# A change to a kernel

A Trainium2 kernel in Tile for eight cores. Each change is traced through the code before it is run; then its result is given, and at the end why.

## The inputs

From the reference program:

~~~python
D_MODEL = 1024
BATCH = 1
SEQ = 256
DEPTH = 2
CTX_LEN = 256
GRID_W = 64
N_MIXERS = 2
N_HEADS = 8
HEAD_DIM = 64
V_DIM = 2 * HEAD_DIM
QK_WIDTH = N_HEADS * 2 * HEAD_DIM
V_WIDTH = N_HEADS * V_DIM
ROPE_THETA = 10000.0
ROPE_PAIRS = HEAD_DIM // 4
N_FOURIER_GROUPS = 4
FOURIER_GROUP = D_MODEL // N_FOURIER_GROUPS
D_FF = 2816
N_MOD = 9
Q_BLOCK = 128
EPS = 1e-6
N_ATTN_LAYERS = (DEPTH + N_MIXERS - 1) // N_MIXERS
N_FOURIER_LAYERS = DEPTH // N_MIXERS
kernel_name = "hybrid_diffattn_fnet_macaron_dit_block"
_drawn_inputs = setup_float32
def setup_float32(seed: int = 0) -> dict:
    key = jax.random.key(0)
    ks = jax.random.split(key, 24)
    nrm = jax.random.normal
    f32 = jnp.float32
    NA, NF = N_ATTN_LAYERS, N_FOURIER_LAYERS
    return {
        "x": nrm(ks[0], (BATCH, SEQ, D_MODEL), f32),
        "c": nrm(ks[1], (BATCH, D_MODEL), f32),
        "ctx": nrm(ks[2], (BATCH, CTX_LEN, D_MODEL), f32),
        "c_ctx": nrm(ks[3], (D_MODEL,), f32),
        "norm_g": 1.0 + 0.05 * nrm(ks[4], (DEPTH, 3, D_MODEL), f32),
        "w_mod": 0.5 * nrm(ks[5], (DEPTH, D_MODEL, N_MOD * D_MODEL), f32) * D_MODEL ** -0.5,
        "b_mod": 0.01 * nrm(ks[6], (DEPTH, N_MOD * D_MODEL), f32),
        "ffn1_w_gu": nrm(ks[7], (DEPTH, D_MODEL, 2 * D_FF), f32) * D_MODEL ** -0.5,
        "ffn1_w_d": nrm(ks[8], (DEPTH, D_FF, D_MODEL), f32) * D_FF ** -0.5,
        "ffn2_w_gu": nrm(ks[9], (DEPTH, D_MODEL, 2 * D_FF), f32) * D_MODEL ** -0.5,
        "ffn2_w_d": nrm(ks[10], (DEPTH, D_FF, D_MODEL), f32) * D_FF ** -0.5,
        "attn_w_qkv": nrm(ks[11], (NA, D_MODEL, 2 * QK_WIDTH + V_WIDTH), f32) * D_MODEL ** -0.5,
        "attn_w_o": nrm(ks[12], (NA, V_WIDTH, D_MODEL), f32) * V_WIDTH ** -0.5,
        "attn_q_g": 1.0 + 0.05 * nrm(ks[13], (NA, HEAD_DIM), f32),
        "attn_k_g": 1.0 + 0.05 * nrm(ks[14], (NA, HEAD_DIM), f32),
        "attn_lam_q1": 0.1 * nrm(ks[15], (NA, HEAD_DIM), f32),
        "attn_lam_k1": 0.1 * nrm(ks[16], (NA, HEAD_DIM), f32),
        "attn_lam_q2": 0.1 * nrm(ks[17], (NA, HEAD_DIM), f32),
        "attn_lam_k2": 0.1 * nrm(ks[18], (NA, HEAD_DIM), f32),
        "attn_sub_g": 1.0 + 0.05 * nrm(ks[19], (NA, V_DIM), f32),
        "fourier_w": nrm(ks[20], (NF, D_MODEL, D_MODEL), f32) * D_MODEL ** -0.5,
    }
def setup_float32(seed=0):
    import zlib
    import numpy as np
    out = dict(_drawn_inputs(seed))
    spreads = {}
    factors = {'norm_g': 2.694,
     'b_mod': 3.318,
     'attn_q_g': 8.0,
     'attn_k_g': 8.0,
     'attn_lam_q1': 6.559,
     'attn_lam_k1': 8.0,
     'attn_lam_q2': 6.974,
     'attn_lam_k2': 8.0,
     'attn_sub_g': 4.837}
    for name, (base, spread) in spreads.items():
        noise = np.random.default_rng([zlib.crc32(name.encode()), seed]).standard_normal(out[name].shape)
        drawn = base * np.exp(spread * noise) if base else spread * noise
        out[name] = __import__('jax').numpy.asarray(drawn.astype(out[name].dtype))
    for name, factor in factors.items():
        out[name] = (out[name] * factor).astype(out[name].dtype)
    return out
def setup_inputs():
    return {k: jnp.asarray(v).astype(jnp.bfloat16) for k, v in setup_float32(0).items()}
~~~

## The kernel

This version passes the check below.

~~~python
import math
import numpy as np
import ml_dtypes
import concourse.bass as bass
from concourse import mybir
A8 = ("core_a", "core_b", "hbm")
ALU = mybir.AluOpType
AF = mybir.ActivationFunctionType
AX = mybir.AxisListType
F32, F16, BF, I32 = mybir.dt.float32, mybir.dt.float16, mybir.dt.bfloat16, mybir.dt.int32
GRP = [list(range(8))]
FF = 352
MT = ((0, 128), (128, 128), (256, 96))
def input_shard_spec():
    return {
        "c": (None, A8),
        "c_ctx": (A8,),
        "w_mod": (None, A8, None),
        "ffn1_w_d": (None, A8, None),
        "ffn2_w_d": (None, A8, None),
        "attn_w_o": (None, A8, None),
        "fourier_w": (None, None, A8),
    }
def _consts():
    n = np.arange(256)
    ang = 2 * np.pi * np.outer(n, n) / 256
    C = (np.cos(ang) / 16).reshape(2, 128, 256).transpose(1, 0, 2).reshape(128, 512)
    S = (np.sin(ang) / 16).reshape(2, 128, 256).transpose(1, 0, 2).reshape(128, 512)
    ident = np.eye(128)
    perm = np.zeros((128, 128))
    for p in range(128):
        perm[p ^ 16, p] = 1.0
    k16 = np.concatenate([ident, perm, C, S, -S], axis=1).astype(np.float16)
    blk = np.kron(np.eye(2), np.ones((64, 64))) / 64
    kbf = np.concatenate([ident, blk, np.full((128, 128), 1 / 1024), np.full((128, 128), 1 / 128)], axis=1)
    kbf = kbf.astype(ml_dtypes.bfloat16)
    rows = np.repeat(np.arange(4, dtype=np.float32), 64)
    cols = np.tile(np.arange(64, dtype=np.float32), 4)
    inv = (10000.0 ** (-(np.arange(16, dtype=np.float32) / 16))).astype(np.float32)
    a = np.concatenate([rows[:, None] * inv, cols[:, None] * inv], axis=-1).reshape(256, 2, 16)
    cos, sin = np.cos(a), np.sin(a)
    ct = np.zeros((128, 256), np.float32)
    st = np.zeros((128, 256), np.float32)
    for p in range(128):
        ax, hh, i = (p // 32) % 2, (p // 16) % 2, p % 16
        ct[p] = cos[:, ax, i]
        st[p] = sin[:, ax, i] * (-1.0 if hh == 0 else 1.0)
    kf = np.concatenate([ct, st], axis=1).astype(np.float32)
    return k16, kbf, kf
def kernel(tc, ins, outs):
    nc = tc.nc
    V, S, P, T, Y = nc.vector, nc.scalar, nc.gpsimd, nc.tensor, nc.sync
    ET = mybir.EngineType
    NOSYNC = mybir.DependencyInfo(mybir.DependencyClass.NoSync, mybir.DependencyReason.DATA)
    SYNC = mybir.DependencyInfo(mybir.DependencyClass.Sync, mybir.DependencyReason.DATA)
    c16, cbf, cf = _consts()
    d16, dbf, dfl = nc.inline_tensor(c16, name="k16"), nc.inline_tensor(cbf, name="kbf"), nc.inline_tensor(cf, name="kfl")
    pid = Y.partition_id()
    with tc.sbuf_pool(name="sb", bufs=1) as sb, tc.sbuf_pool(name="wk", bufs=2) as wk, tc.psum_pool(name="ps", bufs=1) as ps, tc.manual_schedule(engines={ET.PE, ET.Activation, ET.DVE, ET.SP, ET.Pool}):
        def bank(tag, bufs, dt=F32):
            return ps.tile([128, 512] if dt == F32 else [128, 1024], dt, tag=tag, bufs=bufs, name=tag)
        def gu_bank(dt=F32):
            return bank("gu", 3, dt)
        def dn_bank(dt=F32):
            return bank("dn", 3, dt)
        def sm_bank(dt=F32):
            return bank("sm", 2, dt)
        MW = {"m0": 32, "m1": 64, "m2": 24, "m3": 72}
        order = []
        loads = []
        paced = [False]
        def ld(out, in_, after=None):
            i = Y.dma_start(out=out, in_=in_)
            if paced[0]:
                tc.add_manual_dep(i.ins, loads[-2].ins.name, SYNC, reason="pace")
            if after is not None:
                tc.add_manual_dep(i.ins, after.ins.name, SYNC, reason="pace")
            loads.append(i)
            return i
        craw = sb.tile([128, 2], BF, name="craw")
        wm0 = sb.tile([128, 9216], BF, tag="wm", name="wm0")
        k16 = sb.tile([128, 1792], F16, name="k16s")
        kbf = sb.tile([128, 512], BF, name="kbfs")
        kfl = sb.tile([128, 512], F32, name="kfls")
        id16, perm16 = k16[:, 0:128], k16[:, 128:256]
        idbf, blk64, on1024, on128 = kbf[:, 0:128], kbf[:, 128:256], kbf[:, 256:384], kbf[:, 384:512]
        xt = [wk.tile([128, 1024], BF, tag="rv", bufs=4, name=f"xt{g}") for g in range(4)]
        xo = sb.tile([64, 1024], BF, name="xo")
        bm = sb.tile([72, 2, 128], BF, name="bm")
        ng = sb.tile([48, 128], BF, name="ng")
        tok = [ins["ctx"][0][0:128, :], ins["ctx"][0][128:256, :], ins["x"][0][0:128, :], ins["x"][0][128:256, :]]
        wgu, wd = {}, {}
        def ld_gu(l, f, parts=1):
            w = sb.tile([128, 8, 2, FF], BF, name=f"wgu{l}{f}")
            wgu[l, f] = w
            n = 8 // parts
            out = []
            for j in range(2):
                src = ins[f"ffn{f}_w_gu"][l][:, bass.ds(pid * FF + j * 2816, FF)].rearrange("(k p) f -> p k f", p=128)
                for q in range(parts):
                    out.append(lambda o=w[:, q * n:(q + 1) * n, j, :], s=src[:, q * n:(q + 1) * n, :], **kw: ld(o, s, **kw))
            return out
        def ld_d(l, f):
            w = sb.tile([128, 3, 1024], BF, name=f"wd{l}{f}")
            ld(w[:, 0:2, :], ins[f"ffn{f}_w_d"][l][0:256, :].rearrange("(k p) f -> p k f", p=128))
            ld(w[0:96, 2, :], ins[f"ffn{f}_w_d"][l][256:352, :])
            wd[l, f] = w
        S.dma_start(out=craw[:, 0:1], in_=ins["c"][0].rearrange("(p o) -> p o", o=1))
        S.dma_start(out=craw[:, 1:2], in_=ins["c_ctx"].rearrange("(p o) -> p o", o=1))
        ld(xt[0][:], tok[0])
        ld(k16[:, 0:256], d16[:, 0:256])
        ld(wm0[:, 0:2048], ins["w_mod"][0][:, 0:2048])
        ld(kbf[:], dbf[:, :])
        ld(ng[:], ins["norm_g"].rearrange("l j (a p) -> (l j a) p", p=128))
        ld(bm[:], ins["b_mod"].rearrange("l (b p) -> b l p", p=128))
        ld(xt[1][:], tok[1])
        gu01 = ld_gu(0, 1, 2)
        gu01[0]()
        eps = sb.tile([128, 1], F32, name="eps")
        V.memset(eps[:], 1e-6)
        mhalf = sb.tile([128, 1], F32, name="mhalf")
        V.memset(mhalf[:], -0.5)
        ones1 = sb.tile([1, 128], F32, name="ones1")
        V.memset(ones1[:], 1.0)
        wz = sb.tile([128, 128], F16, name="wz")
        V.memset(wz[:], 0.0)
        def warm(n, tile):
            for _ in range(n):
                T.matmul(tile[:, 0:128], lhsT=wz[:], rhs=wz[:], start=True, stop=True)
        def rsqrt(out, v, w, name):
            t = wk.tile([128, w], F32, tag=f"rs_t{w}", name=name + "t")
            u = wk.tile([128, w], F32, tag=f"rs_u{w}", name=name + "u")
            V.tensor_scalar(out.bitcast(I32), v.bitcast(I32), -0.5, float(0x5F1FFFF9), ALU.mult, ALU.add)
            yield
            V.tensor_tensor(t[:], out, out, ALU.mult)
            yield
            V.scalar_tensor_tensor(u[:], t[:], -0.703952253, v, ALU.mult, ALU.mult)
            yield
            V.scalar_tensor_tensor(out, u[:], 0.703952253 * 2.38924456, out, ALU.add, ALU.mult)
            yield
            V.tensor_tensor(t[:], out, out, ALU.mult)
            yield
            V.scalar_tensor_tensor(u[:], t[:], -0.5, v, ALU.mult, ALU.mult)
            yield
            V.scalar_tensor_tensor(out, u[:], 1.5, out, ALU.add, ALU.mult)
        def run(*gens):
            gens = list(gens)
            while gens:
                for g in list(gens):
                    if next(g, StopIteration) is StopIteration:
                        gens.remove(g)
        def late(g, n):
            for _ in range(n):
                yield
            yield from g
        opened = []
        def out_tile(kind):
            c = kind[0]
            if c == "p":
                return wk.tile([128, 8, 128], F16, tag="rv", bufs=4, name="rv")
            if c == "h":
                return wk.tile([128, 8, 8, 16], F16, tag="hall", bufs=4, name="hall")
            if c == "r":
                return wk.tile([128, 8, 16], F32, tag="rb", bufs=4, name="rb")
            if c == "m":
                return sb.tile([128, 8, MW[kind]], F32, name="mr" + kind)
            if c == "f":
                return sb.tile([128, 8, 2, 16], F16, name="fr")
            return wk.tile([128, 1024], BF, tag="xr", name="oall")
        def view(kind, t):
            if kind[0] == "h":
                return t[:].rearrange("p r a t -> p r (a t)")
            if kind[0] == "f":
                return t[:].rearrange("p a h t -> p a (h t)")
            return t[:]
        def open_next():
            if not order or opened:
                return
            kind = order.pop(0)
            t = out_tile(kind)
            o = view(kind, t)
            cm = tc.collective(replica_groups=GRP, shared_outs=[o], sems=1, stream=kind)
            opened.append((kind, t, o, cm, cm.__enter__()))
        def exchange(kind, in_):
            print("ORD", kind, flush=True)
            order.append(kind)
            open_next()
            k2, t, o, cm, cc = opened.pop()
            assert k2 == kind, (k2, kind)
            c = kind[0]
            pat = dict(rearrange="R p S f -> S p R f") if c in "pf" else dict(repeat="R p f -> S (R p) f" if c == "o" else "R p f -> S p R f")
            inc = cc.remote_dma_broadcast_einops(o, in_, remote_sem=cc.sems[0], **pat)
            cc.wait_inc(cc.sems[0], inc, acquire=[o])
            cm.__exit__(None, None, None)
            open_next()
            return t
        wms = [wm0]
        cs = sb.tile([128, 2], F16, name="cs")
        S.activation(cs[:], craw[:], AF.Silu)
        cop = {}
        def mods_partial(l, b0, b1, nv, name, stream):
            n = b1 - b0
            pm = sm_bank()
            for b in range(b0, b1):
                T.matmul(pm[:, (b - b0) * nv:(b - b0 + 1) * nv], lhsT=wms[l][:, b * 128:(b + 1) * 128], rhs=cs[:, 0:nv], start=True, stop=True)
            mine = sb.tile([128, n * nv], F32, name=name + "p")
            cop[name] = V.tensor_copy(mine[:], pm[:, 0:n * nv])
            return exchange(stream, mine[:])
        bt = sb.tile([128, 2, 72], F32, name="bt")
        gt = sb.tile([128, 2, 3, 8], F32, name="gt")
        md = {(0, 0): sb.tile([128, 9, 8], F32, name="md00"), (0, 1): sb.tile([128, 9, 8], F32, name="md01"), (1, 0): sb.tile([128, 9, 8], F32, name="md10")}
        md16 = {}
        coef = {}
        def mods_finish(l, every, b0, b1, nv):
            n = b1 - b0
            tot = sb.tile([128, n * nv], F32, name=f"mt{l}{b0}")
            V.tensor_reduce(tot[:], every[:].rearrange("p r f -> p f r"), AX.X, ALU.add)
            for v in reversed(range(nv)):
                V.tensor_tensor(md[l, v][:].rearrange("p k a -> p (k a)")[:, b0:b1], tot[:].rearrange("p (n v) -> p n v", v=nv)[:, :, v], bt[:, l, b0:b1], ALU.add)
        def mod_ab(l, v, j):
            a = sb.tile([128, 8], F32, name=f"ca{l}{v}{j}")
            V.scalar_tensor_tensor(a[:], md[l, v][:, 3 * j + 1, :], 1.0, gt[:, l, j, :], ALU.add, ALU.mult)
            coef[l, v, j] = (a, md[l, v][:, 3 * j, :])
        def mod_b16(l, j, vs):
            t = sb.tile([128, 8, len(vs)], F16, name=f"sh{l}{j}")
            for i, v in enumerate(vs):
                V.tensor_scalar(t[:, :, i], md[l, v][:, 3 * j, :], 16.0 if (l, j) == (1, 1) else 1.0, None, ALU.mult)
            md16[l, j] = t
        def mod_gate(l, v, j):
            if j == 1:
                coef[l, v, "g", j] = md[l, v][:, 5, :]
            else:
                g = sb.tile([128, 8], F32, name=f"cg{l}{v}{j}")
                V.tensor_scalar(g[:], md[l, v][:, 3 * j + 2, :], 8.0, None, ALU.mult)
                coef[l, v, "g", j] = g[:]
        ss = [sb.tile([128, 1], F32, name=f"ss{g}") for g in range(4)]
        r0 = [sb.tile([128, 1], F32, name=f"r0{g}") for g in range(4)]
        xT = {}
        def stat(g, eng):
            junk = wk.tile([128, 1024], F16, tag="junk", name="junk")
            if eng is S:
                S.activation(junk[:], xt[g][:], AF.Square, scale=1 / 32, accum_out=ss[g][:])
            else:
                V.scalar_tensor_tensor(junk[:], xt[g][:], 1 / 1024, xt[g][:], ALU.mult, ALU.mult, accum_out=ss[g][:])
            if g == 0:
                V.tensor_scalar(ss[g][:], ss[g][:], 1e-6, None, ALU.add)
                run(rsqrt(r0[g][:], ss[g][:], 1, "r0n"))
            else:
                P.tensor_scalar(ss[g][:], ss[g][:], 1e-6, None, ALU.add)
                P.tensor_tensor(r0[g][:], ss[g][:], mhalf[:], ALU.pow)
        def xnorm(g, split=False):
            xr = wk.tile([128, 1024], F16, tag="xr", name="xr")
            V.tensor_scalar(xr[:], xt[g][:], r0[g][:], None, ALU.mult)
            pxs = [dn_bank(F16), dn_bank(F16)] if split else [dn_bank(F16)] * 2
            for a in range(8):
                T.transpose(pxs[a // 4][:, a * 128:(a + 1) * 128], xr[:, a * 128:(a + 1) * 128], id16)
            xT[g] = pxs
        h0 = [wk.tile([128, 8, 8, 16], F16, tag="hall", bufs=4, name=f"h0{g}").rearrange("p r a t -> p (r a t)").rearrange("p (a q) -> p a q", a=8) for g in range(4)]
        def h0_evac(g, eng):
            a_, b_ = coef[0, 1 if g < 2 else 0, 0]
            for a in KO:
                src = xT[g][a // 4][:, a * 128:(a + 1) * 128]
                if eng is V or (eng is None and a < 4):
                    V.tensor_scalar(h0[g][:, a, :], src, a_[:, a:a + 1], b_[:, a:a + 1], ALU.mult, ALU.add)
                else:
                    S.activation(h0[g][:, a, :], src, AF.Identity, bias=b_[:, a:a + 1], scale=a_[:, a:a + 1])
        KO = (0, 4, 1, 5, 2, 6, 3, 7)
        wp = gu_bank()
        warm(30, wp)
        stat(0, V)
        m00 = mods_partial(0, 0, 16, 2, "m00", "m0")
        xnorm(0, True)
        pb = sm_bank(BF)
        T.transpose(pb[:, 144:192], ng[:], idbf[0:48, 0:48])
        for l in range(2):
            T.transpose(pb[:, l * 72:(l + 1) * 72], bm[:, l, :], idbf[0:72, 0:72])
        V.tensor_copy(gt[:].rearrange("p l j a -> p (l j a)"), pb[:, 144:192])
        V.tensor_copy(bt[:].rearrange("p l b -> p (l b)"), pb[:, 0:144])
        stat(1, S)
        gu01[1](after=cop["m00"])
        gu01[2]()
        gu01[3]()
        ld(xt[2][:], tok[2])
        ld(wm0[:, 2048:4096], ins["w_mod"][0][:, 2048:4096])
        ld(wm0[:, 4096:6144], ins["w_mod"][0][:, 4096:6144])
        ld(xt[3][:], tok[3])
        ld_d(0, 1)
        for g in range(4):
            ld(xo[g * 16:(g + 1) * 16, :], (ins["ctx"][0] if g < 2 else ins["x"][0])[bass.ds(pid * 16 + (g % 2) * 128, 16), :])
        wq = sb.tile([128, 8, 3, 128], BF, name="wq")
        def loads_2(after):
          for j in (1, 2, 0):
            ld(wq[:, :, j, :], ins["attn_w_qkv"][0][:, bass.ds(pid * 128 + j * 1024, 128)].rearrange("(k p) f -> p k f", p=128), after=after if j == 1 else None)
          for j_, nm in enumerate(("attn_q_g", "attn_k_g")):
            for hf in range(2):
                Y.dma_start(out=qkg[hf * 64:(hf + 1) * 64, j_:j_ + 1], in_=ins[nm][0].rearrange("(p o) -> p o", o=1))
          ld(kfl[:], dfl[:, :])
          ld(wm0[:, 6144:9216], ins["w_mod"][0][:, 6144:9216])
          Y.dma_start(out=sg[:], in_=ins["attn_sub_g"][0].rearrange("(p o) -> p o", o=1))
          for j_, nm in enumerate(("attn_lam_q1", "attn_lam_k1", "attn_lam_q2", "attn_lam_k2")):
            Y.dma_start(out=lamv[:, j_, :], in_=ins[nm][:, :])
          ld(wo[:], ins["attn_w_o"][0])
          paced[0] = True
        qkg = sb.tile([128, 2], BF, name="qkg")
        sg = sb.tile([128, 1], BF, name="sg")
        lamv = sb.tile([1, 4, 64], BF, name="lamv")
        wo = sb.tile([128, 1024], BF, name="wo")
        def late_loads(after):
            gu = ld_gu(0, 2, 2)
            gu[0](after=after)
            for i in gu[1:]:
                i()
            ld_d(0, 2)
            ld(k16[:, 256:1792], d16[:, 256:1792])
            ld(wf[:], ins["fourier_w"][0].rearrange("(g k p) f -> p g k f", g=4, p=128))
            wm1 = sb.tile([128, 9216], BF, tag="wm", name="wm1")
            wms.append(wm1)
            for j in range(6):
                ld(wm1[:, j * 1536:(j + 1) * 1536], ins["w_mod"][1][:, j * 1536:(j + 1) * 1536])
            for i in ld_gu(1, 1, 2):
                i()
            ld_d(1, 1)
            for i in ld_gu(1, 2, 2):
                i()
            ld_d(1, 2)
        wf = sb.tile([128, 4, 2, 128], BF, name="wf")
        warm(20, wp)
        mods_finish(0, m00, 0, 16, 2)
        mod_ab(0, 1, 0)
        h0_evac(0, None)
        xnorm(1)
        mod_ab(0, 0, 0)
        h0_evac(1, V)
        def gu_tile(act, mi, rhs, l, f, rb=None):
            m0, mw = MT[mi]
            pg = gu_bank()
            for j in range(2):
                for i, k in enumerate(KO):
                    T.matmul(pg[0:mw, j * 128:(j + 1) * 128], lhsT=wgu[l, f][:, k, j, m0:m0 + mw], rhs=rhs(k), start=(i == 0), stop=(i == 7))
            sl = wk.tile([128, 128], F32, tag="sl", bufs=3, name="sl")
            if rb is None:
                S.activation(sl[0:mw, :], pg[0:mw, 0:128], AF.Silu)
                V.scalar_tensor_tensor(act[0:mw, mi, :], pg[0:mw, 128:256], 0.0625, sl[0:mw, :], ALU.mult, ALU.mult)
            else:
                r, bg = rb
                gr = wk.tile([128, 2, 128], F32, tag="gr", bufs=3, name="gr")
                V.tensor_tensor(gr[0:mw, 0, :], pg[0:mw, 0:128], r[0:mw], ALU.mult)
                S.activation(sl[0:mw, :], gr[0:mw, 0, :], AF.Silu, bias=bg[0:mw, mi:mi + 1])
                V.scalar_tensor_tensor(gr[0:mw, 1, :], pg[0:mw, 128:256], 0.0625, r[0:mw], ALU.mult, ALU.mult)
                return lambda: V.scalar_tensor_tensor(act[0:mw, mi, :], gr[0:mw, 1, :], bg[0:mw, 3 + mi:4 + mi], sl[0:mw, :], ALU.add, ALU.mult)
        def ffn_gu(rhs, l, f, rb=None, between=()):
            act = wk.tile([128, 3, 128], F16, tag="act", bufs=3, name="act")
            between = list(between)
            pend = None
            for mi in range(3):
                p2 = gu_tile(act, mi, rhs, l, f, rb)
                if pend is not None:
                    pend()
                pend = p2
                if between:
                    b = between.pop(0)
                    if b is not None:
                        b()
            if pend is not None:
                pend()
            return act
        def ffn_bias(l, f, j):
            pm = sm_bank()
            for jj in range(2):
                for mi, (m0, mw) in enumerate(MT):
                    c = jj * 3 + mi
                    for k in range(8):
                        T.matmul(pm[0:mw, c:c + 1], lhsT=wgu[l, f][:, k, jj, m0:m0 + mw], rhs=md16[l, j][:, k, :], start=(k == 0), stop=(k == 7))
            t = sb.tile([128, 6], F32, name=f"gb{l}{f}")
            for c0, c1, mw in ((0, 2, 128), (2, 3, 96), (3, 5, 128), (5, 6, 96)):
                V.tensor_scalar(t[0:mw, c0:c1], pm[0:mw, c0:c1], 1.0 if c0 < 3 else 0.0625, None, ALU.mult)
            return t
        def down(act, w, kts, gate, stream, mid=None):
            part = wk.tile([128, 8, 8, 16], F16, tag="part", bufs=3, name="part")
            pds = [dn_bank(), dn_bank()]
            n = len(kts)
            early = [(h, i) for h in range(2) for i in range(n - 1)]
            for h, i in early + [(0, n - 1), (1, n - 1)]:
                mi, mw = kts[i]
                if i == n - 1 and h == 0 and mid is not None:
                    mid()
                for q in range(4):
                    T.matmul(pds[h][:, q * 128:(q + 1) * 128], lhsT=w(mi, mw, h * 4 + q), rhs=act(mi, mw), start=(i == 0 and q == 0), stop=(i == n - 1 and q == 3))
            for a in range(4):
                S.activation(part[:, :, a, :], pds[0][:, a * 128:(a + 1) * 128].rearrange("p (s t) -> p s t", s=8), AF.Identity, scale=gate[:, a:a + 1])
            V.tensor_tensor(part[:].rearrange("p s a t -> p a s t")[:, 4:8], pds[1][:].rearrange("p (a s t) -> p a s t", a=4, s=8), gate[:, 4:8, None, None].to_broadcast([128, 4, 8, 16]), ALU.mult)
            return exchange("p" + stream, part[:].rearrange("p s a t -> p s (a t)"))
        def ffn_down(act, l, f, gate, stream, mid=None):
            return down(lambda mi, mw: act[0:mw, mi, :], lambda mi, mw, a: wd[l, f][0:mw, mi, a * 128:(a + 1) * 128], [(i, m[1]) for i, m in enumerate(MT)], gate, stream, mid)
        def resid_sum(rv, xr):
            psu = sm_bank()
            for r in range(8):
                T.matmul(psu[:, 0:128], lhsT=id16, rhs=rv[:, r, :], start=(r == 0), stop=(r == 7))
            return V.tensor_tensor(xr[:].rearrange("p a t -> p (a t)"), xr[:].rearrange("p a t -> p (a t)"), psu[:, 0:128], ALU.add)
        def norm_send(xr, a_, stream):
            xa = wk.tile([128, 8, 16], F16, tag="xa", bufs=3, name="xa")
            V.tensor_tensor(xa[:], xr[:], a_[:, :, None].to_broadcast([128, 8, 16]), ALU.mult)
            sq = wk.tile([128, 8, 16], BF, tag="sq", bufs=3, name="sq")
            S.activation(sq[:], xr[:], AF.Square)
            h = exchange("h" + stream, xa[:].rearrange("p a t -> p (a t)"))
            return h, sq
        def norm_rms(sq, stream, out, lnexp):
            pm = sm_bank()
            for a in range(8):
                T.matmul(pm[:, 0:16], lhsT=on1024, rhs=sq[:, a, :], start=(a == 0), stop=(a == 7))
            rr = wk.tile([128, 16], F32, tag="rr", bufs=3, name="rr")
            if lnexp:
                S.activation(rr[:], pm[:, 0:16], AF.Ln, bias=eps[:])
                last["rr"] = S.activation(rr[:], rr[:], AF.Exp, scale=-0.5)
                rb = exchange("r" + stream, rr[:])
                out.append(rb[:].rearrange("p r t -> p (r t)"))
                return
            yield
            vv = wk.tile([128, 16], F32, tag="vv", bufs=3, name="vv")
            V.tensor_scalar(vv[:], pm[:, 0:16], 1e-6, None, ALU.add)
            yield from rsqrt(rr[:], vv[:], 16, "nr")
            rb = exchange("r" + stream, rr[:])
            out.append(rb[:].rearrange("p r t -> p (r t)"))
        st = ("0", "1")
        acts = [None] * 4
        hA, rA, sqs = [None] * 4, [None] * 4, [None] * 4
        def n1(g, j, l=0):
            v = 1 if g < 2 else 0
            resid_sum(rvs[g], xres[g])
            hA[g], sqs[g] = norm_send(xres[g], coef[l, v, j][0], st[g % 2])
        last = {}
        def n2g(g):
            o = []
            yield from norm_rms(sqs[g], st[g % 2], o, False)
            rA[g] = o[0]
        def n2(g, lnexp=False):
            o = []
            run(norm_rms(sqs[g], st[g % 2], o, lnexp))
            rA[g] = o[0]
        rvs = [None] * 4
        xres = []
        def own_rows():
            po = sm_bank(BF)
            for a in range(8):
                T.transpose(po[:, a * 64:(a + 1) * 64], xo[:, a * 128:(a + 1) * 128], idbf[0:64, 0:64])
            for g in range(4):
                t = sb.tile([128, 8, 16], F32, name=f"xres{g}")
                V.tensor_copy(t[:], po[:, 0:512].rearrange("p (a q) -> p a q", a=8)[:, :, g * 16:(g + 1) * 16])
                xres.append(t)
        mm = {}
        def m01_send():
            mm["01"] = mods_partial(0, 16, 48, 2, "m01", "m1")
        stat(2, S)
        acts[0] = ffn_gu(lambda k: h0[0][:, k, :], 0, 1)
        xnorm(2)
        acts[1] = ffn_gu(lambda k: h0[1][:, k, :], 0, 1, between=(lambda: (h0_evac(2, V), m01_send(), loads_2(cop["m01"])), lambda: stat(3, S), None))
        xnorm(3)
        acts[2] = ffn_gu(lambda k: h0[2][:, k, :], 0, 1, between=(lambda: h0_evac(3, S), None, own_rows))
        mods_finish(0, mm["01"], 16, 48, 2)
        for v in (1, 0):
            mod_gate(0, v, 0)
            mod_ab(0, v, 1)
        mod_gate(0, 0, 1)
        mod_b16(0, 1, (0, 1))
        rvs[0] = ffn_down(acts[0], 0, 1, coef[0, 1, "g", 0], st[0])
        acts[3] = ffn_gu(lambda k: h0[3][:, k, :], 0, 1)
        S.preload_act_table_set("natural_log_exp_and_others")
        rvs[1] = ffn_down(acts[1], 0, 1, coef[0, 1, "g", 0], st[1])
        n1(0, 1)
        gf = sb.tile([128, 2, 2], F32, name="gf")
        qkg16 = sb.tile([128, 2], F16, name="qkg16")
        V.tensor_copy(qkg16[:], qkg[:])
        pgx = sm_bank()
        T.matmul(pgx[:, 0:2], lhsT=id16, rhs=qkg16[:], start=True, stop=True)
        T.matmul(pgx[:, 2:4], lhsT=perm16, rhs=qkg16[:], start=True, stop=True)
        V.tensor_copy(gf[:].rearrange("p s j -> p (s j)"), pgx[:, 0:4])
        V.tensor_scalar(gf[:, :, 0], gf[:, :, 0], 0.125, None, ALU.mult)
        ctab = sb.tile([128, 2, 2, 256], F32, name="ctab")
        for s in range(2):
            for j in range(2):
                V.tensor_scalar(ctab[:, s, j, :], kfl[:, s * 256:(s + 1) * 256], gf[:, s, j:j + 1], None, ALU.mult)
        rvs[2] = ffn_down(acts[2], 0, 1, coef[0, 0, "g", 0], st[0], lambda: n2(0, True))
        n1(1, 1)
        rvs[3] = ffn_down(acts[3], 0, 1, coef[0, 0, "g", 0], st[1], lambda: n2(1, True))
        m02 = mods_partial(0, 48, 72, 1, "m02", "m2")
        gb = {}
        qb_ = sb.tile([128, 3, 2], F32, name="qkvb")
        pm = sm_bank()
        for j in range(3):
            for k in range(8):
                T.matmul(pm[:, j * 2:j * 2 + 2], lhsT=wq[:, k, j, :], rhs=md16[0, 1][:, k, :], start=(k == 0), stop=(k == 7))
        V.tensor_copy(qb_[:].rearrange("p j v -> p (j v)"), pm[:, 0:6])
        lp = sb.tile([1, 2, 64], F32, name="lp")
        V.tensor_tensor(lp[:], lamv[:, 0::2, :], lamv[:, 1::2, :], ALU.mult)
        ls = sb.tile([1, 2], F32, name="ls")
        V.tensor_reduce(ls[:], lp[:], AX.X, ALU.add)
        le = sb.tile([1, 2], F32, name="le")
        S.activation(le[:], ls[:], AF.Exp)
        nl = sb.tile([1, 1], F32, name="nl")
        V.scalar_tensor_tensor(nl[:], le[:, 1:2], -0.2, le[:, 0:1], ALU.add, ALU.subtract)
        sgs = sb.tile([128, 1], F32, name="sgs")
        V.tensor_scalar(sgs[:], sg[:], 0.8, None, ALU.mult)
        qk = sb.tile([128, 2, 256], F16, name="qk")
        kc = sb.tile([128, 256], F16, name="kc")
        vtok = sb.tile([128, 4, 128], F16, name="vtok")
        def proj(g):
            pk = dn_bank()
            js = (1, 2) if g < 2 else (0, 1, 2)
            for j in js:
                for k in range(8):
                    T.matmul(pk[:, j * 128:(j + 1) * 128], lhsT=wq[:, k, j, :], rhs=hA[g][:, :, k, :], start=(k == 0), stop=(k == 7))
            return pk
        def qkv(g, pk):
            v = 1 if g < 2 else 0
            n0 = 1 if g < 2 else 0
            nn = 2 - n0
            t0 = (g % 2) * 128
            W = nn * 128
            raw = wk.tile([128, 3, 128], F32, tag="raw", name="raw")
            V.tensor_tensor(raw[:, n0:3, :], pk[:, n0 * 128:384].rearrange("p (j t) -> p j t", t=128), rA[g][:, None, :].to_broadcast([128, 3 - n0, 128]), ALU.mult)
            yield
            r16 = wk.tile([128, 2, 128], F16, tag="r16", name="r16")
            sq = wk.tile([128, 2, 128], BF, tag="hsq", name="hsq")
            for j in range(n0, 2):
                S.activation(sq[:, j, :], raw[:, j, :], AF.Square, bias=qb_[:, j, v:v + 1])
            V.tensor_tensor(r16[:, n0:2, :], raw[:, n0:2, :], qb_[:, n0:2, v:v + 1].to_broadcast([128, nn, 128]), ALU.add)
            if g >= 2:
                psw = gu_bank()
                T.matmul(psw[:, 0:256], lhsT=perm16, rhs=r16[:].rearrange("p j t -> p (j t)"), start=True, stop=True)
            pm = sm_bank()
            T.matmul(pm[:, 0:W], lhsT=blk64, rhs=sq[:, n0:2, :].rearrange("p j t -> p (j t)"), start=True, stop=True)
            yield
            r = wk.tile([128, 2, 128], F32, tag="hr", name="hr")
            rf = r[:, n0:2, :].rearrange("p j t -> p (j t)")
            S.activation(rf, pm[:, 0:W], AF.Ln, bias=eps[:])
            S.activation(rf, rf, AF.Exp, scale=-0.5)
            if g >= 2:
                m1 = wk.tile([128, 2, 128], F32, tag="m1", name="m1")
                m2 = wk.tile([128, 2, 128], F32, tag="m2", name="m2")
                V.tensor_tensor(m1[:], r16[:], ctab[:, 0, :, t0:t0 + 128], ALU.mult)
                V.tensor_tensor(m2[:], psw[:, 0:256].rearrange("p (j t) -> p j t", j=2), ctab[:, 1, :, t0:t0 + 128], ALU.mult)
                V.tensor_tensor(m1[:], m1[:], m2[:], ALU.add)
                V.tensor_tensor(qk[:, :, t0:t0 + 128], m1[:], r[:], ALU.mult)
            else:
                V.scalar_tensor_tensor(kc[:, t0:t0 + 128], r16[:, 1, :], gf[:, 0, 1:2], r[:, 1, :], ALU.mult, ALU.mult)
            yield
            vT = wk.tile([128, 128], F16, tag="vT", name="vT")
            S.activation(vT[:], raw[:, 2, :], AF.Identity, bias=qb_[:, 2, v:v + 1])
            pv = sm_bank(F16)
            T.transpose(pv[:, 0:128], vT[:], id16)
            S.copy(vtok[:, g, :], pv[:, 0:128])
        n1(2, 1)
        pks = [proj(0)]
        n2(2, True)
        n1(3, 1)
        pks.append(proj(1))
        n2(3, True)
        late_loads(last["rr"])
        pks.append(proj(2))
        run(qkv(0, pks[0]), late(qkv(1, pks[1]), 1))
        pks.append(proj(3))
        run(qkv(2, pks[2]), late(qkv(3, pks[3]), 1))
        pnl = sm_bank()
        T.matmul(pnl[:, 0:1], lhsT=ones1[:], rhs=nl[:], start=True, stop=True)
        nlam = sb.tile([128, 1], F32, name="nlam")
        V.tensor_copy(nlam[:], pnl[:, 0:1])
        es, rz = {}, {}
        def scores(qb, c):
            pS = gu_bank()
            q_ = qk[c * 64:(c + 1) * 64, 0, qb * 128:(qb + 1) * 128]
            T.matmul(pS[:, 0:256], lhsT=q_, rhs=kc[c * 64:(c + 1) * 64, :], start=True, stop=True)
            T.matmul(pS[:, 256:512], lhsT=q_, rhs=qk[c * 64:(c + 1) * 64, 1, :], start=True, stop=True)
            nm = wk.tile([128, 1], F32, tag="nm", bufs=4, name="nm")
            V.tensor_reduce(nm[:], pS[:], AX.X, ALU.max, negate=True)
            yield
            e = wk.tile([128, 512], F16, tag="e", bufs=4, name="e")
            z = wk.tile([128, 1], F32, tag="z", bufs=4, name="z")
            S.activation(e[:], pS[:], AF.Exp, bias=nm[:], accum_out=z[:])
            yield
            r = wk.tile([128, 1], F32, tag="rz", bufs=4, name="rz")
            V.reciprocal(r[:], z[:])
            if c == 1:
                V.tensor_tensor(r[:], r[:], nlam[:], ALU.mult)
                V.tensor_scalar(e[:], e[:], r[:], None, ALU.mult)
            es[qb, c], rz[qb, c] = e, r
        on = {}
        def attend(qb):
            am = wk.tile([128, 512], F16, tag="am", name="am")
            V.scalar_tensor_tensor(am[:], es[qb, 0][:], rz[qb, 0][:], es[qb, 1][:], ALU.mult, ALU.add)
            yield
            pT = sm_bank(F16)
            for kb in range(4):
                T.transpose(pT[:, kb * 128:(kb + 1) * 128], am[:, kb * 128:(kb + 1) * 128], id16)
            aT = wk.tile([128, 512], F16, tag="aT", name="aT")
            if qb == 0:
                S.copy(aT[:], pT[:, 0:512])
            else:
                V.tensor_copy(aT[:], pT[:, 0:512])
            yield
            pO = dn_bank()
            for kb in range(4):
                T.matmul(pO[:, 0:128], lhsT=vtok[:, kb, :], rhs=aT[:, kb * 128:(kb + 1) * 128], start=(kb == 0), stop=(kb == 3))
            osq = wk.tile([128, 128], BF, tag="osq", name="osq")
            S.activation(osq[:], pO[:, 0:128], AF.Square)
            yield
            pm = sm_bank()
            T.matmul(pm[:, 0:128], lhsT=on128, rhs=osq[:], start=True, stop=True)
            ro = wk.tile([128, 128], F32, tag="ro", name="ro")
            S.activation(ro[:], pm[:, 0:128], AF.Ln, bias=eps[:])
            S.activation(ro[:], ro[:], AF.Exp, scale=-0.5)
            yield
            t = wk.tile([128, 128], F16, tag="on", name="on")
            V.scalar_tensor_tensor(t[:], pO[:, 0:128], sgs[:], ro[:], ALU.mult, ALU.mult)
            on[qb] = t
            rvs[2 + qb] = down(lambda mi, mw: on[qb][:], lambda mi, mw, a: wo[:, a * 128:(a + 1) * 128], [(0, 128)], coef[0, 0, "g", 1], st[qb])
        def both(a, b, c):
            run(a, b)
            yield
            yield from c
        run(scores(0, 0), late(scores(0, 1), 0), late(scores(1, 0), 1), late(scores(1, 1), 1))
        run(attend(0), attend(1))
        mods_finish(0, m02, 48, 72, 1)
        mod_ab(0, 0, 2)
        mod_gate(0, 0, 2)
        mod_b16(0, 2, (0,))
        gb[0, 2] = ffn_bias(0, 2, 2)
        S.preload_act_table(AF.Silu)
        def ffn_layer(l, f, gate, bias, nxt, pre=(None, None, None), post=(), mid=()):
            h2 = hA[2]
            a0 = ffn_gu(lambda k: h2[:, :, k, :], l, f, (rA[2], bias), between=pre[:3])
            g3 = n2g(3) if pre[0] is None and pre[2] is not None else None
            rvs[2] = ffn_down(a0, l, f, gate, st[0], (lambda: next(g3)) if g3 else None)
            if g3:
                run(g3)
            h3, r3 = hA[3], rA[3]
            if nxt is not None:
                bt_ = (None, lambda: n1(2, nxt[1], nxt[0]), lambda: n2(2))
            else:
                bt_ = (None, None, lambda: final(0))
            a1 = ffn_gu(lambda k: h3[:, :, k, :], l, f, (r3, bias), between=bt_)
            for m in post:
                m()
            rvs[3] = ffn_down(a1, l, f, gate, st[1])
            for m in mid:
                m()
        def final(i):
            resid_sum(rvs[2 + i], xres[2 + i])
            xb = wk.tile([128, 8, 16], BF, tag="xb", name="xb")
            V.tensor_copy(xb[:], xres[2 + i][:])
            pt = sm_bank(BF)
            for a in range(8):
                T.transpose(pt[0:16, a * 128:(a + 1) * 128], xb[:, a, :], idbf)
            ot = wk.tile([16, 1024], BF, tag="junk", name="ot")
            V.tensor_copy(ot[:], pt[0:16, :])
            oall = exchange("o" + st[i], ot[:])
            Y.dma_start(out=outs[0][0][i * 128:(i + 1) * 128, :], in_=oall[:])
        pq = sb.tile([128, 8, 2, 128], F16, name="pq")
        def fold(s):
            for mt in range(2):
                pp = dn_bank()
                for kt in range(2):
                    o = 256 + s * 512 + kt * 256 + mt * 128
                    T.matmul(pp[:].rearrange("p (g f) -> p g f", g=4), lhsT=k16[:, o:o + 128], rhs=wf[:, :, kt, :], start=(kt == 0), stop=(kt == 1))
                if mt == 0:
                    V.tensor_copy(pq[:, mt::2, s, :], pp[:].rearrange("p (g f) -> p g f", g=4))
                else:
                    S.copy(pq[:, mt::2, s, :], pp[:].rearrange("p (g f) -> p g f", g=4))
        fold(0)
        n1(2, 2)
        fold(1)
        n1(3, 2)
        n2(2)
        m1 = mods_partial(1, 0, 72, 1, "m1", "m3")
        def mods1_fin():
            mods_finish(1, m1, 0, 72, 1)
            for j in range(3):
                mod_ab(1, 0, j)
                mod_gate(1, 0, j)
                mod_b16(1, j, (0,))
        def bias(l, f, j):
            def go():
                gb[l, f] = ffn_bias(l, f, j)
            return go
        ffn_layer(0, 2, coef[0, 0, "g", 2], gb[0, 2], (1, 0), pre=(lambda: n2(3), None, mods1_fin), post=(bias(1, 1, 0),))
        ffn_layer(1, 1, coef[1, 0, "g", 0], gb[1, 1], (1, 1), pre=(None, None, lambda: n1(3, 0, 1)))
        pf = dn_bank()
        for i in range(2):
            g = 2 + i
            if i == 1:
                n1(3, 1, 1)
                g3 = n2g(3)
                run(g3)
            hc = wk.tile([128, 8, 128], F16, tag="hc", name="hc")
            hv = hA[g][:].rearrange("p r a t -> p a r t")
            V.tensor_copy(hc[:, 0:4, :].rearrange("p a (r t) -> p a r t", r=8), hv[:, 0:4])
            S.copy(hc[:, 4:8, :].rearrange("p a (r t) -> p a r t", r=8), hv[:, 4:8])
            ph = dn_bank()
            for n_, k in enumerate(KO):
                T.matmul(ph[:, 0:256], lhsT=hc[:, k, :], rhs=pq[:, k, :, :].rearrange("p s f -> p (s f)"), start=(n_ == 0), stop=(n_ == 7))
            prt = sm_bank()
            T.matmul(prt[:, 0:1], lhsT=rA[g][0:1, :], rhs=ones1[0:1, 0:1], start=True, stop=True)
            rt = wk.tile([128, 1], F32, tag="rt", name="rt")
            V.tensor_copy(rt[:], prt[:, 0:1])
            t = wk.tile([128, 256], F16, tag="hp", name="hp")
            V.tensor_scalar(t[:], ph[:, 0:256], rt[:], None, ALU.mult)
            for s in range(2):
                o = 256 + (0 if s == 0 else 1024) + i * 256
                T.matmul(pf[:, 0:256], lhsT=t[:, s * 128:(s + 1) * 128], rhs=k16[:, o:o + 256], start=(i == 0 and s == 0), stop=(i == 1 and s == 1))
            if i == 0:
                for k in range(8):
                    T.matmul(pf[:, 0:1], lhsT=pq[:, k, 0, :], rhs=md16[1, 1][:, k, :], start=False, stop=False)
        fo = sb.tile([128, 8, 2, 16], F16, name="fo")
        V.tensor_copy(fo[:].rearrange("p s h t -> p h s t"), pf[:, 0:256].rearrange("p (h s t) -> p h s t", h=2, s=8))
        fr = exchange("f", fo[:].rearrange("p s h t -> p s (h t)"))
        gb[1, 2] = ffn_bias(1, 2, 2)
        tmp = wk.tile([128, 8, 2, 16], F32, tag="ftmp", name="ftmp")
        V.tensor_tensor(tmp[:], fr[:], coef[1, 0, "g", 1][:, :, None, None].to_broadcast([128, 8, 2, 16]), ALU.mult)
        for i in range(2):
            g = 2 + i
            V.tensor_tensor(xres[g][:], xres[g][:], tmp[:, :, i, :], ALU.add)
            hA[g], sqs[g] = norm_send(xres[g], coef[1, 0, 2][0], st[i])
        n2(2)
        n2(3)
        ffn_layer(1, 2, coef[1, 0, "g", 2], gb[1, 2], None)
        final(1)
~~~

## The check

Each version is built for the chip and then run in the instruction-level simulator with its race detector on. The run must end, and the outputs must be finite and agree with the reference within bounds. A version can fail by a data race, a semaphore race, a deadlock, NaN or inf, wrong values, a read of memory that it has not written, or a refusal by the build. The simulator fills memory that was never written with NaN and refuses most reads of bytes that still belong to an earlier tile. Tile gives a tile its slot at its first write; tiles of one tag take their slots in the order in which the code first writes them, while other ready work may be reordered; a deadlock over slots is found when the kernel is built. The race detector takes semaphore waits and drains, with what follows from them, as order. Queue order serves between TensorE's matmuls and transposes, except in the row-tile case below; on another engine it does not order a compute instruction's write after an earlier compute instruction's read, whatever the distance. It also counts as data races, when nothing orders them, two engines on one PSUM bank and 32-partition quadrant, reads included; two matmuls from different row tiles of one tiling mode into one bank and quadrant; and two Pool instructions in which different Q7 cores both read or both write the same 16 partitions, the cores being counted from each operand's start partition. A wait on an engine's compute instruction covers its earlier compute instructions. Most reads of SBUF or PSUM bytes last written under another tensor's name are refused, padding included.

## Change 1, to the kernel above

~~~diff
--- before.py
+++ after.py
@@ -120,6 +120,8 @@
         V.memset(eps[:], 1e-6)
         mhalf = sb.tile([128, 1], F32, name="mhalf")
         V.memset(mhalf[:], -0.5)
+        ones16 = sb.tile([16, 128], F32, name="ones16")
+        V.memset(ones16[:], 1.0)
         ones1 = sb.tile([1, 128], F32, name="ones1")
         V.memset(ones1[:], 1.0)
         wz = sb.tile([128, 128], F16, name="wz")
@@ -160,6 +162,8 @@
                 return wk.tile([128, 8, 128], F16, tag="rv", bufs=4, name="rv")
             if c == "h":
                 return wk.tile([128, 8, 8, 16], F16, tag="hall", bufs=4, name="hall")
+            if c == "c":
+                return wk.tile([128, 8, 80], F32, tag="hctx", name="hctx")
             if c == "r":
                 return wk.tile([128, 8, 16], F32, tag="rb", bufs=4, name="rb")
             if c == "m":
@@ -344,9 +348,9 @@
             else:
                 r, bg = rb
                 gr = wk.tile([128, 2, 128], F32, tag="gr", bufs=3, name="gr")
-                V.tensor_tensor(gr[0:mw, 0, :], pg[0:mw, 0:128], r[0:mw], ALU.mult)
+                V.tensor_tensor(gr[0:mw, 0, :].rearrange("p (r t) -> p r t", r=8), pg[0:mw, 0:128].rearrange("p (r t) -> p r t", r=8), r[0:mw], ALU.mult)
                 S.activation(sl[0:mw, :], gr[0:mw, 0, :], AF.Silu, bias=bg[0:mw, mi:mi + 1])
-                V.scalar_tensor_tensor(gr[0:mw, 1, :], pg[0:mw, 128:256], 0.0625, r[0:mw], ALU.mult, ALU.mult)
+                V.scalar_tensor_tensor(gr[0:mw, 1, :].rearrange("p (r t) -> p r t", r=8), pg[0:mw, 128:256].rearrange("p (r t) -> p r t", r=8), 0.0625, r[0:mw], ALU.mult, ALU.mult)
                 return lambda: V.scalar_tensor_tensor(act[0:mw, mi, :], gr[0:mw, 1, :], bg[0:mw, 3 + mi:4 + mi], sl[0:mw, :], ALU.add, ALU.mult)
         def ffn_gu(rhs, l, f, rb=None, between=()):
             act = wk.tile([128, 3, 128], F16, tag="act", bufs=3, name="act")
@@ -406,6 +410,22 @@
             return h, sq
         def norm_rms(sq, stream, out, lnexp):
             pm = sm_bank()
+            if not lnexp:
+                for a in range(8):
+                    T.matmul(pm[0:16, 0:1], lhsT=sq[:, a, :], rhs=on1024[:, 0:1], start=(a == 0), stop=(a == 7))
+                yield
+                v1 = wk.tile([16, 1], F32, tag="v1", name="v1")
+                V.tensor_scalar(v1[:], pm[0:16, 0:1], 1e-6, None, ALU.add)
+                P.tensor_tensor(v1[:], v1[:], mhalf[0:16, :], ALU.pow)
+                yield
+                dg = wk.tile([16, 16], F32, tag="dg", name="dg")
+                V.tensor_scalar(dg[:], id16[0:16, 0:16], v1[:], None, ALU.mult)
+                T.matmul(pm[:, 16:32], lhsT=ones16[:], rhs=dg[:], start=True, stop=True)
+                rr = wk.tile([128, 16], F32, tag="rr", bufs=3, name="rr")
+                V.tensor_copy(rr[:], pm[:, 16:32])
+                rb = exchange("r" + stream, rr[:])
+                out.append(rb)
+                return
             for a in range(8):
                 T.matmul(pm[:, 0:16], lhsT=on1024, rhs=sq[:, a, :], start=(a == 0), stop=(a == 7))
             rr = wk.tile([128, 16], F32, tag="rr", bufs=3, name="rr")
@@ -413,26 +433,37 @@
                 S.activation(rr[:], pm[:, 0:16], AF.Ln, bias=eps[:])
                 last["rr"] = S.activation(rr[:], rr[:], AF.Exp, scale=-0.5)
                 rb = exchange("r" + stream, rr[:])
-                out.append(rb[:].rearrange("p r t -> p (r t)"))
-                return
-            yield
-            vv = wk.tile([128, 16], F32, tag="vv", bufs=3, name="vv")
-            V.tensor_scalar(vv[:], pm[:, 0:16], 1e-6, None, ALU.add)
-            yield from rsqrt(rr[:], vv[:], 16, "nr")
-            rb = exchange("r" + stream, rr[:])
-            out.append(rb[:].rearrange("p r t -> p (r t)"))
+                out.append(rb)
         st = ("0", "1")
         acts = [None] * 4
         hA, rA, sqs = [None] * 4, [None] * 4, [None] * 4
         def n1(g, j, l=0):
             v = 1 if g < 2 else 0
             resid_sum(rvs[g], xres[g])
+            if v == 1:
+                a_ = coef[l, v, j][0]
+                xc = wk.tile([128, 80], F32, tag="xc", name="xc")
+                V.tensor_tensor(xc[:, 0:64].bitcast(F16).rearrange("p (a t) -> p a t", a=8), xres[g][:], a_[:, :, None].to_broadcast([128, 8, 16]), ALU.mult)
+                sq = wk.tile([128, 8, 16], BF, tag="sq", bufs=3, name="sq")
+                S.activation(sq[:], xres[g][:], AF.Square)
+                hA[g], sqs[g] = xc, sq
+                return
             hA[g], sqs[g] = norm_send(xres[g], coef[l, v, j][0], st[g % 2])
         last = {}
         def n2g(g):
             o = []
             yield from norm_rms(sqs[g], st[g % 2], o, False)
             rA[g] = o[0]
+        def n2c(g):
+            pm = sm_bank()
+            for a in range(8):
+                T.matmul(pm[:, 0:16], lhsT=on1024, rhs=sqs[g][:, a, :], start=(a == 0), stop=(a == 7))
+            rr = hA[g][:, 64:80]
+            S.activation(rr, pm[:, 0:16], AF.Ln, bias=eps[:])
+            S.activation(rr, rr, AF.Exp, scale=-0.5)
+            t = exchange("c" + st[g % 2], hA[g][:])
+            hA[g] = t[:, :, 0:64].bitcast(F16).rearrange("p r (a t) -> p r a t", a=8)
+            rA[g] = t[:, :, 64:80]
         def n2(g, lnexp=False):
             o = []
             run(norm_rms(sqs[g], st[g % 2], o, lnexp))
@@ -479,10 +510,9 @@
         for s in range(2):
             for j in range(2):
                 V.tensor_scalar(ctab[:, s, j, :], kfl[:, s * 256:(s + 1) * 256], gf[:, s, j:j + 1], None, ALU.mult)
-        rvs[2] = ffn_down(acts[2], 0, 1, coef[0, 0, "g", 0], st[0], lambda: n2(0, True))
+        rvs[2] = ffn_down(acts[2], 0, 1, coef[0, 0, "g", 0], st[0], lambda: n2c(0))
         n1(1, 1)
-        rvs[3] = ffn_down(acts[3], 0, 1, coef[0, 0, "g", 0], st[1], lambda: n2(1, True))
-        m02 = mods_partial(0, 48, 72, 1, "m02", "m2")
+        rvs[3] = ffn_down(acts[3], 0, 1, coef[0, 0, "g", 0], st[1], lambda: n2c(1))
         gb = {}
         qb_ = sb.tile([128, 3, 2], F32, name="qkvb")
         pm = sm_bank()
@@ -517,7 +547,7 @@
             t0 = (g % 2) * 128
             W = nn * 128
             raw = wk.tile([128, 3, 128], F32, tag="raw", name="raw")
-            V.tensor_tensor(raw[:, n0:3, :], pk[:, n0 * 128:384].rearrange("p (j t) -> p j t", t=128), rA[g][:, None, :].to_broadcast([128, 3 - n0, 128]), ALU.mult)
+            V.tensor_tensor(raw[:, n0:3, :].rearrange("p j (r t) -> p j r t", r=8), pk[:, n0 * 128:384].rearrange("p (j r t) -> p j r t", r=8, t=16), rA[g][:, None, :, :].to_broadcast([128, 3 - n0, 8, 16]), ALU.mult)
             yield
             r16 = wk.tile([128, 2, 128], F16, tag="r16", name="r16")
             sq = wk.tile([128, 2, 128], BF, tag="hsq", name="hsq")
@@ -555,6 +585,7 @@
         n1(3, 1)
         pks.append(proj(1))
         n2(3, True)
+        m02 = mods_partial(0, 48, 72, 1, "m02", "m2")
         late_loads(last["rr"])
         pks.append(proj(2))
         run(qkv(0, pks[0]), late(qkv(1, pks[1]), 1))
@@ -625,23 +656,25 @@
         mod_b16(0, 2, (0,))
         gb[0, 2] = ffn_bias(0, 2, 2)
         S.preload_act_table(AF.Silu)
-        def ffn_layer(l, f, gate, bias, nxt, pre=(None, None, None), post=(), mid=()):
+        def ffn_layer(l, f, gate, bias, nxt, pre=(None, None, None), g3=None, btw=None, post=()):
             h2 = hA[2]
-            a0 = ffn_gu(lambda k: h2[:, :, k, :], l, f, (rA[2], bias), between=pre[:3])
-            g3 = n2g(3) if pre[0] is None and pre[2] is not None else None
+            a0 = ffn_gu(lambda k: h2[:, :, k, :], l, f, (rA[2], bias), between=pre)
+            if g3 is not None:
+                g3 = n2g(3)
             rvs[2] = ffn_down(a0, l, f, gate, st[0], (lambda: next(g3)) if g3 else None)
             if g3:
                 run(g3)
             h3, r3 = hA[3], rA[3]
             if nxt is not None:
-                bt_ = (None, lambda: n1(2, nxt[1], nxt[0]), lambda: n2(2))
+                bt_ = (btw, lambda: n1(2, nxt[1], nxt[0]), None)
             else:
                 bt_ = (None, None, lambda: final(0))
             a1 = ffn_gu(lambda k: h3[:, :, k, :], l, f, (r3, bias), between=bt_)
+            g2 = n2g(2) if nxt is not None else None
+            rvs[3] = ffn_down(a1, l, f, gate, st[1], (lambda: (next(g2), next(g2))) if g2 else None)
+            if g2:
+                run(g2)
             for m in post:
-                m()
-            rvs[3] = ffn_down(a1, l, f, gate, st[1])
-            for m in mid:
                 m()
         def final(i):
             resid_sum(rvs[2 + i], xres[2 + i])
@@ -681,8 +714,8 @@
             def go():
                 gb[l, f] = ffn_bias(l, f, j)
             return go
-        ffn_layer(0, 2, coef[0, 0, "g", 2], gb[0, 2], (1, 0), pre=(lambda: n2(3), None, mods1_fin), post=(bias(1, 1, 0),))
-        ffn_layer(1, 1, coef[1, 0, "g", 0], gb[1, 1], (1, 1), pre=(None, None, lambda: n1(3, 0, 1)))
+        ffn_layer(0, 2, coef[0, 0, "g", 2], gb[0, 2], (1, 0), pre=(lambda: n2(3), None, None), btw=mods1_fin, post=(bias(1, 1, 0),))
+        ffn_layer(1, 1, coef[1, 0, "g", 0], gb[1, 1], (1, 1), pre=(None, None, lambda: n1(3, 0, 1)), g3=True)
         pf = dn_bank()
         for i in range(2):
             g = 2 + i
@@ -698,7 +731,7 @@
             for n_, k in enumerate(KO):
                 T.matmul(ph[:, 0:256], lhsT=hc[:, k, :], rhs=pq[:, k, :, :].rearrange("p s f -> p (s f)"), start=(n_ == 0), stop=(n_ == 7))
             prt = sm_bank()
-            T.matmul(prt[:, 0:1], lhsT=rA[g][0:1, :], rhs=ones1[0:1, 0:1], start=True, stop=True)
+            T.matmul(prt[:, 0:1], lhsT=rA[g][0:1].rearrange("p r t -> p (r t)"), rhs=ones1[0:1, 0:1], start=True, stop=True)
             rt = wk.tile([128, 1], F32, tag="rt", name="rt")
             V.tensor_copy(rt[:], prt[:, 0:1])
             t = wk.tile([128, 256], F16, tag="hp", name="hp")
~~~

### Trace

1. The diff, in order:
   - `ones16` [16,128] F32, set by `V.memset`.
   - `out_tile` kind "c": tag `hctx` [128,8,80] F32, bufs 2.
   - `gu_tile`: r operand becomes [p,8,16], and gr and pg are viewed to match.
   - `norm_rms`: the non-lnexp branch now uses a column sum, a Pool pow, a diagonal and an fp32 matmul. `rsqrt` at width 16 goes. rA becomes 3-D.
   - `n1` for g<2 writes `xc` and sends nothing. `n2c` sends h and r together on streams "c0"/"c1".
   - `m02` moves to just before `late_loads`.
   - `qkv` uses 4-D views.
   - `ffn_layer` gets new hooks: `g3`, `btw`, `g2`, later `post`.
   - `prt` flattens rA.

2. Space, in bytes per partition with small tiles at 32.
   - sb weights and constants: wm 18432, k16 3584, kbf 1024, kfl 2048, xo 2048, bm 512, ng 256, wgu 45056, wd 24576, wq 6144, wo 2048, wf 2048, lamv 512. Sum 108288.
   - sb work: mr 6144, fr and fo 1024, partials 768, bt/gt/md 1632, mt 768, xres 2048, ctab 4096, lp 512, ones1 512, wz 256, qk/kc/vtok 2560, pq 4096, small tiles 1376. Sum 25792.
   - wk large tags: rv 8192, xr 4096, hall 8192, rb 2048, junk 4096, sl 1536, gr 3072, act 2304, part 6144, xa 768, sq 768, rr 192. Sum 41408.
   - wk attention and tail: raw 3072, r16 1024, hsq 1024, hr/m1/m2 6144, vT 512, e 4096, am 2048, aT 2048, osq 512, ro 1024, on 512, xb 512, hc 4096, hp 1024, ftmp 2048, small tiles 576. Sum 30272.
   - Together 205760. New: hctx 5120, xc 640, ones16 512, v1 64, dg 128, giving 212224.
   - The Trainium skill gives about 208 KiB usable on trn2, which is 212992. About 768 bytes remain. It fits on this count, though "about" leaves a small risk.

3. Who writes `xc` before it is sent? V writes `xc[:, 0:64].bitcast(F16)`, 64 words being 128 halves = 8×16. S writes columns 64..79 by Ln and then Exp in `n2c`. `exchange("c"...)` reads all 80 columns, so every byte is written under that name. Could a pair of finite halves look like an F32 NaN? That needs an upper half of at least 0x7F80, while finite fp16 stops at 0x7BFF. No.

4. Is the receive side consistent? The in-view is [128,80]. The pattern "R p f -> S p R f" fills `t[:]` [128,8,80], and `view` returns `t[:]` for "c". Columns 0:64 bitcast give [128,8,128], split to (a t) = 8×16 with row step 160 halves. `proj` slices `[:, :, k, :]` as [128,8,16], the shape it had from hall. rA is [128,8,16] with row step 80. In `qkv`, the broadcast [128,3-n0,8,16] has three free dims, the same count as the gate multiply in `down`; raw and pk split 128 into 8×16, matching token order r*16+t.

5. `norm_rms` numerically: lhsT = `sq[:, a, :]` [128,16], rhs = a column of 1/1024, so pm[t,0] is the mean square of token t over eight a. V adds 1e-6 into v1 [16,1]; Pool raises it to mhalf = -0.5; dg is identity times v1. `ones16.T @ dg` sums one nonzero per column, so each of 128 partitions gets r[t]. Both operands are F32 on 16 partitions from 0. `ones16`, `mhalf` and `id16` are written early. Pool touches SBUF only, partitions 0..15, all on core 0.

6. PSUM in that branch: does the second matmul disturb column 0, or meet a V read in the bank? It is `start=True` at columns 16:32, which by the Trainium skill clears written-bits, not data. It needs dg, which needs the pow, which needs V's read of column 0, so V is finished with the bank. V's later `tensor_copy` waits for the matmul. K=128 and K=16 matmuls have that same chain between them, so no row-tile overlap arises.

7. Generator trips. `n2g(2)` in the mid hook: the first next issues matmuls up to yield one; the second issues the add and pow up to yield two; `run(g2)` finishes diagonal, matmul, copy and exchange "r0". Between them `down` uses only dn banks, so the sm bank stays held without pressure. `n2g(3)` with one next leaves two segments for `run(g3)`. Exchange "p" completes before exchange "r", and `opened` is empty at each entry, so the assertion holds.

8. `ffn_layer` order. First call: `pre[0]` runs `n2(3)`, so rA[3] exists before `h3, r3 = ...`; `btw` runs `mods1_fin` after tile 0 of a1, before `n1(2, 0, 1)` needs coef[1,0,0]. `post` computes gb[1,1] after md16[1,0] exists and before the second call's arguments. Second call: `pre[2]` sets hA[3], g3 sets rA[3], and g2 sets rA[2] for the Fourier step. Third call: nxt None makes g2 None and `mid` None; `n2(2)` and `n2(3)` came before. Values are available at every use.

9. Moved `m02`: it reads wm0 columns 6144:9216, filled in `loads_2`. wm1 shares the one-slot tag wm and is first written in `late_loads`, after m02's matmuls in code order, so slot order holds. `last["rr"]` is set by `n2(3, True)` just before. Three dn banks hold pks 0..2, as `proj` asks; m02 takes an sm bank whose predecessor is already consumed by Ln.

10. Tag rotation: hctx sees two tiles in two slots. hall now gives its first reused slots to groups 2 and 3; h0[0], h0[1] were read by `ffn_gu` far earlier. xc has two uses in two slots. rb sees fewer tiles, and sq is consumed by `n2c(0)` before `n1(1, 1)`. No cycle of slots appears.

11. `prt`: `rA[g][0:1]` of the rb tile flattens contiguous 8×16 to [1,128], legal as lhsT. Group 2 and 3 rA are tiles, and tiles elsewhere take `None` and partial indexing, as with `a_[:, :, None]`.

12. Weighing: no fault was met. The riskiest new access is the F16 view of the packed tile, closed by the two writers in step 3 and the strides in step 4. What remains uncertain is the thin space margin, which would show as a build refusal. A pass is forecast.

Verdict before the run: it passes the check (chance of passing: 77 in 100).

### Result

The version passed the check.

## Why change 1 passed

A near version produced NaN or inf:

~~~text
concourse.bass_interp.WorkerFailure: Worker process crashed during simulation: 4 (exit code 1), 6 (exit code 1), 7 (exit code 1)
Worker 4 raised bass_rust.NonfiniteError: xc_789 has 128 nan elements, 0.625%
(The other workers' errors are in this exception's `raised`, and on stderr.)
~~~

From that version to this one:

~~~diff
--- before.py
+++ after.py
@@ -164,5 +164,5 @@
                 return wk.tile([128, 8, 8, 16], F16, tag="hall", bufs=4, name="hall")
             if c == "c":
-                return wk.tile([128, 8, 160], F16, tag="hctx", name="hctx")
+                return wk.tile([128, 8, 80], F32, tag="hctx", name="hctx")
             if c == "r":
                 return wk.tile([128, 8, 16], F32, tag="rb", bufs=4, name="rb")
@@ -443,6 +443,6 @@
             if v == 1:
                 a_ = coef[l, v, j][0]
-                xc = wk.tile([128, 160], F16, tag="xc", name="xc")
-                V.tensor_tensor(xc[:, 0:128].rearrange("p (a t) -> p a t", a=8), xres[g][:], a_[:, :, None].to_broadcast([128, 8, 16]), ALU.mult)
+                xc = wk.tile([128, 80], F32, tag="xc", name="xc")
+                V.tensor_tensor(xc[:, 0:64].bitcast(F16).rearrange("p (a t) -> p a t", a=8), xres[g][:], a_[:, :, None].to_broadcast([128, 8, 16]), ALU.mult)
                 sq = wk.tile([128, 8, 16], BF, tag="sq", bufs=3, name="sq")
                 S.activation(sq[:], xres[g][:], AF.Square)
@@ -459,10 +459,10 @@
             for a in range(8):
                 T.matmul(pm[:, 0:16], lhsT=on1024, rhs=sqs[g][:, a, :], start=(a == 0), stop=(a == 7))
-            rr = hA[g][:, 128:160].bitcast(F32)
+            rr = hA[g][:, 64:80]
             S.activation(rr, pm[:, 0:16], AF.Ln, bias=eps[:])
             S.activation(rr, rr, AF.Exp, scale=-0.5)
             t = exchange("c" + st[g % 2], hA[g][:])
-            hA[g] = t[:, :, 0:128].rearrange("p r (a t) -> p r a t", a=8)
-            rA[g] = t[:, :, 128:160].bitcast(F32)
+            hA[g] = t[:, :, 0:64].bitcast(F16).rearrange("p r (a t) -> p r a t", a=8)
+            rA[g] = t[:, :, 64:80]
         def n2(g, lnexp=False):
             o = []
~~~

It holds because of how the packed context tile is typed. `xc` carries 128 fp16 activations and 16 fp32 reciprocal norms per partition, and the simulator tests most operands that an instruction or a DMA reads, the source of this send among them, for NaN and inf in the dtype of the view through which it is read; the send in `n2c` reads `hA[g][:]` with no bitcast, so there that is the tile's declared dtype.

In the near version `xc` was `[128, 160]` F16, with the norms written through `hA[g][:, 128:160].bitcast(F32)`. Each fp32 norm then reads as two halves, and a half whose exponent bits are all ones and whose fraction is not zero is a NaN in fp16. The count fits: 128 × 160 = 20480 elements, and 128 of them is 0.625%, one column over all 128 partitions. `on1024` puts the same norm in every partition, so one column is one half of one token's norm. It is the low half: `eps` keeps the norm near 1000 at most, and the upper half of such an fp32 value cannot have those five exponent bits all ones. The message names only `xc`, not the column.

This version declares `[128, 80]` F32 and stores the halves through `xc[:, 0:64].bitcast(F16)`. A finite half has at most 0x7BFF apart from its sign, below the 0x7F80 that an fp32 NaN or inf needs in its upper half, so no packed pair is nonfinite, and the norms are ordinary fp32. `hctx` is typed likewise. Peers read back through `t[:, :, 0:64].bitcast(F16)` and `t[:, :, 64:80]`.

On a chip. No chip run of this version is shown, and a pass in the simulator leaves that open.

The trace in hindsight. The forecast was right, and step 3 decided it: it asked whether finite halves can look like an fp32 NaN and closed it with 0x7BFF against 0x7F80. One false step. Step 9 says m02's bank has a "predecessor is already consumed by Ln"; with two `sm` slots, the tile two earlier is the `psu` of `n1(3, 1)`, read by `V.tensor_tensor` in `resid_sum`. The conclusion stands. The space recount agrees: 205760 + 6464 = 212224, a little under the about 208 KiB. The result settles that doubt.

To carry over. When a change packs two dtypes into one tile, check the bit patterns under the dtype of each view that reads them, which is the declared dtype where the read takes no bitcast: finite fp16 pairs are never NaN as fp32, while halves of an fp32 value can be NaN as fp16.
